# A change to a kernel

A Trainium2 kernel in Tile. Each change is traced through the code before it is run; then its result is given, and at the end why.

## The inputs

From the reference program:

~~~python
D_MODEL = 1024
BATCH = 1
SEQ = 256
DEPTH = 1
SSD_EXPAND = 2
SSD_D_INNER = SSD_EXPAND * D_MODEL
SSD_HEAD_DIM = 64
SSD_HEADS = SSD_D_INNER // SSD_HEAD_DIM
SSD_GROUPS = 4
SSD_HEADS_PER_GROUP = SSD_HEADS // SSD_GROUPS
SSD_STATE = 128
SSD_CONV = 4
SSD_CHUNK = 128
SSD_CONV_CH = SSD_D_INNER + 2 * SSD_GROUPS * SSD_STATE
SSD_DT_MIN = 0.001
SSD_DT_MAX = 0.1
DA_HEAD_DIM = 64
DA_HEADS = D_MODEL // (2 * DA_HEAD_DIM)
DA_V_DIM = 2 * DA_HEAD_DIM
DA_WIDTH = DA_HEADS * 2 * DA_HEAD_DIM
Q_BLOCK = 128
N_BRANCH = 2
D_FF = 2816
EPS = 1e-6
IN_SIZES = [SSD_D_INNER, SSD_CONV_CH, SSD_HEADS, DA_WIDTH, DA_WIDTH, DA_WIDTH, N_BRANCH * D_MODEL]
D_IN_PROJ = sum(IN_SIZES)
IN_SPLITS = np.cumsum(IN_SIZES)[:-1].tolist()
kernel_name = "hybrid_ssd_diffattn_macaron_block"
~~~

The reference program's inputs, by name, type and shape:

~~~text
x: float32 [1, 256, 1024]
ffn1_pre_g: float32 [1, 1024]
ffn1_w_gate: float32 [1, 1024, 2816]
ffn1_w_up: float32 [1, 1024, 2816]
ffn1_w_down: float32 [1, 2816, 1024]
ffn1_post_g: float32 [1, 1024]
mix_pre_g: float32 [1, 1024]
w_in: float32 [1, 1024, 10272]
gate_b: float32 [1, 2048]
ssd_conv_w: float32 [1, 4, 3072]
ssd_conv_b: float32 [1, 3072]
ssd_dt_bias: float32 [1, 32]
ssd_A_log: float32 [1, 32]
ssd_D: float32 [1, 32]
ssd_norm_g: float32 [1, 2048]
ssd_w_branch: float32 [1, 2048, 1024]
da_lambda_q1: float32 [1, 64]
da_lambda_k1: float32 [1, 64]
da_lambda_q2: float32 [1, 64]
da_lambda_k2: float32 [1, 64]
da_subln_g: float32 [1, 128]
da_w_branch: float32 [1, 1024, 1024]
w_out: float32 [1, 1024, 1024]
mix_post_g: float32 [1, 1024]
ffn2_pre_g: float32 [1, 1024]
ffn2_w_gate: float32 [1, 1024, 2816]
ffn2_w_up: float32 [1, 1024, 2816]
ffn2_w_down: float32 [1, 2816, 1024]
ffn2_post_g: float32 [1, 1024]
~~~

## The kernel

This version passes the check below. Parts that the changes do not touch are left out, as marked.

~~~python
from contextlib import ExitStack
import concourse.bass as bass
import concourse.tile as tile
from concourse import mybir
from concourse._compat import with_exitstack
F32 = mybir.dt.float32
F32R = mybir.dt.float32r
AF = mybir.ActivationFunctionType
ALU = mybir.AluOpType
AX = mybir.AxisListType
SILU = "silu_and_others"
EXP_LN = "natural_log_exp_and_others"
SIGMOID = "sigmoid_and_others"
P = 128
T = 256
D = 1024
FF = 2816
KD = D // P
EPS = 1e-6
H_SSD = 32
H_ATT = 8
NEG = -1e30
MIX_K4 = 20
FFN_K4 = 10
FORMS = 4
K3_BUFS = 3
K2_BUFS = 6
RAW_BUFS = 3
# ... lines 29 to 34 stand in the diff
TAIL = 3
BG_US = 3.15
GATE_US = 1.35
SSD_US = 1.55
GROUPS = "nsnsh"
BREAK, STOP = object(), object()
@with_exitstack
def tile_hybrid_layer(ctx: ExitStack, tc: tile.TileContext, x, ffn1_pre_g, ffn1_w_gate, ffn1_w_up,
                      ffn1_w_down, ffn1_post_g, mix_pre_g, w_in, gate_b, ssd_conv_w, ssd_conv_b,
                      ssd_dt_bias, ssd_A_log, ssd_D, ssd_norm_g, ssd_w_branch, da_lambda_q1,
                      da_lambda_k1, da_lambda_q2, da_lambda_k2, da_subln_g, da_w_branch, w_out,
                      mix_post_g, ffn2_pre_g, ffn2_w_gate, ffn2_w_up, ffn2_w_down, ffn2_post_g, out):
    nc = tc.nc
    const = ctx.enter_context(tc.tile_pool(name="const", bufs=1))
    sb = ctx.enter_context(tc.tile_pool(name="sb", bufs=1))
    ps = ctx.enter_context(tc.tile_pool(name="ps", bufs=1, space=bass.MemoryType.PSUM))
    dram = ctx.enter_context(tc.tile_pool(name="dram", bufs=1, space=bass.MemoryType.DRAM))
    stage = [None, None]
    def open_stage(name, bufs):
        if stage[0] is not None:
            stage[0].close()
        stage[0] = ExitStack()
        stage[1] = (stage[0].enter_context(tc.tile_pool(name=name, bufs=1)), bufs)
    def k4(shape, name, dt=F32):
        pool, bufs = stage[1]
        return pool.tile(shape, dt, tag="k4", name=name, bufs=bufs)
    def kf(shape, name, dt=F32):
        return stage[1][0].tile(shape, dt, tag="kf", name=name, bufs=FORMS)
    def k3(shape, name, dt=F32):
        return stage[1][0].tile(shape, dt, tag="k3", name=name, bufs=K3_BUFS)
    def k2(shape, name, dt=F32):
        return sb.tile(shape, dt, tag="k2", name=name, bufs=K2_BUFS)
    def jk(shape, name):
        return k2(shape, name)
    def tiny(n, name):
        return sb.tile([P, n], F32, tag=f"tiny{n}", name=name, bufs=10)
    def pj(name):
        return ps.tile([P, 512], F32, tag="pj", name=name, bufs=3)
    def pjt(name):
        return pj(name).rearrange("p (m t) -> p m t", m=2)
    def bg(shape, name):
        return ps.tile(shape, F32, tag="bg", name=name, bufs=5)
    chunks, uses = [], []
    def chunk(parts, nj):
        chunks.append((parts, nj))
        return len(chunks) - 1
    def t_chunk(w, k0, c0):
        uses.append(chunk([(slice(0, T), w[k0:k0 + D, c0:c0 + T])], KD))
    def s_chunk(w, k0, c0):
        return chunk([(slice(0, 512), w[k0:k0 + 512, c0:c0 + 512])], 4)
    def n_chunk(w, k0):
        uses.append(chunk([(slice(0, D), w[k0:k0 + 2 * P, :])], 2))
    w_in2 = w_in[0]
    Z0, XS0, B0, C0, DT0, Q0, KK0, V0, G0 = 0, 2048, 4096, 4608, 5120, 5152, 6176, 7200, 8224
    class Seven:
        def __init__(self, c):
            self.c, self.t = c, {}
    def ffn_chunks(wg, wu, wd):
        for w in (wg, wu):
            for k0 in (0, 512):
                uses.append(s_chunk(w[0], k0, 0))
        c0 = 512
        for kind in GROUPS:
            if kind == "h":
                for k0 in (0, 512):
                    uses.append(chunk([(slice(m * T, (m + 1) * T), w[0][k0:k0 + 512, c0:c0 + T])
# ... lines 101 to 105 left out
            cs = [s_chunk(w[0], k0, c0) for w, k0 in ks]
            if kind == "n":
                uses.extend(cs)
            else:
                seven = Seven(cs)
                uses.extend((seven, i) for i in range(7))
            c0 += 512
        assert c0 == FF
# ... lines 114 to 116 left out
    mix_first = len(chunks)
    for c in range(2):
        for k0 in (0, 512):
            uses.append(s_chunk(w_in2, k0, V0 + c * 512))
# ... lines 121 to 127 left out
        t_chunk(w_in2, 0, Q0 + c * T)
        t_chunk(w_in2, 0, KK0 + c * T)
    for c in range(4):
        for k0 in (0, 512):
            uses.append(s_chunk(w_in2, k0, G0 + c * 512))
    for c in range(2):
        for k0 in range(0, 2 * D, 512):
            uses.append(s_chunk(ssd_w_branch[0], k0, c * 512))
    for c in range(2):
        for k0 in (0, 512):
            uses.append(s_chunk(da_w_branch[0], k0, c * 512))
    for c in range(4):
# ... lines 140 to 146 stand in the diff
        return mix_first <= c < mix_last
    def ring(kind, n, more, name, c, dt=F32):
        i = rings.get(kind, 0) % (n + more)
        rings[kind] = rings.get(kind, 0) + 1
        if i < n or stage[1][1] != FFN_K4 or mixing(c):
            return sb.tile([P, 2 * D], dt, tag=kind, name=name, bufs=n)
        return stage[1][0].tile([P, 2 * D], dt, tag=kind, name=name, bufs=more)
    def raw(name, c):
        return ring("raw", RAW_BUFS, RAW_MORE, name, c)
    def load_to(n):
        while len(raws) < min(n, len(chunks)):
            i = len(raws)
            if sevens and i > sevens[0].c[3]:
                break
            parts, nj = chunks[i]
            r = raw(f"raw{i}", i).rearrange("p (j c) -> p j c", j=nj)
            step = nj // 4 if i == 0 else nj // 2 if i < 4 else nj
            for cols, src in parts:
                src = src.rearrange("(j p) c -> p j c", p=P)
# ... lines 166 to 230 stand in the diff
    def mm_t(acc, w, act, k0=0, first=True, last=True, ks=range(KD)):
        (wh, wl), (ah, al, _) = w, act
        acc = acc if isinstance(acc, list) else [acc[:, m, :] for m in range(2)]
        for m in range(2):
            cs = slice(m * P, (m + 1) * P)
            for j in ks:
                nc.tensor.matmul(acc[m], wh(j)[:, cs], ah(k0 + j), start=first and j == ks[0], stop=False)
                nc.tensor.matmul(acc[m], wh(j)[:, cs], al(k0 + j), start=False, stop=False)
            for j in ks:
                nc.tensor.matmul(acc[m], wl(j)[:, cs], ah(k0 + j), start=False, stop=last and j == ks[-1])
    def mm_nat(acc, w, act, k0, first, last, late, go_on=False):
        (wh, wl), (ah, al) = w, act
        pairs = [(ah, wh), (al, wh), (ah, wl)] if late == "w" else [(ah, wh), (ah, wl), (al, wh)]
        terms = [(p, j) for j in range(4) for p in pairs[:2]] if late == "w" else \
            [(p, j) for p in pairs[:2] for j in range(4)]
        terms += [(pairs[2], j) for j in range(4)]
        for i, ((a, b), j) in enumerate(terms):
            nc.tensor.matmul(acc, a(k0 + j), b(j), start=first and i == 0, stop=last and i == 11,
                             skip_group_check=go_on)
    act_since, act_fence = [], [None]
    order = mybir.DependencyInfo(mybir.DependencyClass.NoSync, mybir.DependencyReason.DATA)
    def act_table(name):
# ... lines 253 to 255 left out
        act_since.clear()
        act_fence[0] = f.ins.name
    def act(*args, **kw):
        a = nc.scalar.activation(*args, **kw)
        if act_fence[0] is not None:
            tc.add_manual_dep(a.ins, act_fence[0], order, reason="activation table")
        act_since.append(a.ins.name)
    order_of, ordered = [ExitStack()], [False]
    def own_order(*engines):
        if not ordered[0]:
            order_of[0].enter_context(tc.manual_schedule(engines=set(engines)))
            ordered[0] = True
    def free_order():
        order_of[0].close()
        ordered[0] = False
    PE, ACT, DVE, SP = (e.engine for e in (nc.tensor, nc.scalar, nc.vector, nc.sync))
    own_order(PE, ACT, DVE, SP)
    stage_a = const.tile([P, P], F32, name="stage_a")
    stage_f = const.tile([KD, P], F32, name="stage_f")
    nc.scalar.dma_start(stage_f, ffn1_pre_g[0].rearrange("(c p) -> c p", p=P))
    h = const.tile([P, 2, D], F32, name="h")
    xv = x[0].rearrange("(b p) d -> p b d", p=P)
    halves = (slice(0, 512), slice(512, D))
    for b in range(2):
        for q in range(2):
            nc.sync.dma_start(h[:, b, halves[q]], xv[:, b, halves[q]])
    open_stage("ffn1", FFN_K4)
    load_to(RAW_BUFS)
    act_table(SILU)
    ident = const.tile([P, P], F32, name="ident")
    nc.gpsimd.memset(ident, 1.0)
    nc.gpsimd.affine_select(out=ident, in_=ident, compare_op=ALU.is_equal, fill=0.0, base=0,
                            pattern=[[-1, P]], channel_multiplier=1)
    eps_c = const.tile([P, 1], F32, name="eps_c")
    nc.gpsimd.memset(eps_c, EPS)
    nhalf = const.tile([P, 1], F32, name="nhalf")
    nc.gpsimd.memset(nhalf, -0.5)
    ones = const.tile([P, P], F32, name="ones")
    nc.gpsimd.memset(ones, 1.0)
    pw = bg([P, P], "warm")
    def warm(n):
        for i in range(n):
            nc.tensor.matmul(pw, ident, ident, start=True, stop=True)
    warm(WARM)
    cols_f = const.tile([P, KD], F32, name="cols_f")
    pt = bg([P, KD], "pt_cols_f")
    nc.tensor.transpose(pt, stage_f, ident[:KD, :KD])
# ... lines 303 to 306 left out
    for name, v in (("mx", mix_pre_g), ("f2", ffn2_pre_g),
                    ("ng", ssd_norm_g), ("cb", ssd_conv_b), ("sg", da_subln_g)):
        n = v.shape[1] // P
        gain_rows.append((row, n, v))
# ... lines 311 to 314 left out
    def new_u(tag):
        for i in range(2):
            uT[i] = sb.tile([P, 4, 2, T], F32R, tag="u8", name=f"u{i}_{tag}", bufs=2)
    act_u = (lambda j: uT[j // 4][:, j % 4, 0, :], lambda j: uT[j // 4][:, j % 4, 1, :],
             lambda j: uT[j // 4][:, j % 4, :, :])
    uh, ul, _ = act_u
    def sum_sq(ss, src, fold, name):
        junk = jk([P, 512], name)
        nc.scalar.activation(junk, src, AF.Square, scale=(fold / D) ** 0.5, accum_out=ss)
    def rstd_of(ss, fold, name):
        r = tiny(1, name)
        nc.gpsimd.tensor_scalar(r, ss[:, 0:1], ss[:, 1:2], fold * EPS, ALU.add, ALU.add)
# ... lines 327 to 330 left out
    def turn(b, q, src, g, to, name):
        pu = bg([P, 4, P], f"pu_{name}{b}{q}")
        for i in range(4):
            nc.tensor.transpose(pu[:, i, :], src[:, i * P:(i + 1) * P], ident)
        hi, lo = to(q)
        for i in range(4):
            nc.scalar.activation(hi[:, i, :], pu[:, i, :], AF.Identity, scale=g(q * 4 + i))
        for i in range(4):
            nc.vector.scalar_tensor_tensor(lo[:, i, :], pu[:, i, :], g(q * 4 + i), hi[:, i, :].bitcast(F32),
                                           ALU.mult, ALU.subtract)
        return pu
    def in_u(b):
        bs = slice(b * P, (b + 1) * P)
        return lambda q: (uT[q][:, :, 0, bs], uT[q][:, :, 1, bs])
    def of_block(to):
        parts = [to(q) for q in range(2)]
        return lambda j: parts[j // 4][0][:, j % 4, :], lambda j: parts[j // 4][1][:, j % 4, :]
    def rms(b, tag, eng=None):
        ss = tiny(2, f"ss_{tag}{b}")
        for q in range(2):
            src = h[:, b, halves[q]]
            if eng is nc.vector:
                nc.vector.scalar_tensor_tensor(jk([P, 512], f"sq_{tag}{b}{q}"), src, 1.0 / D, src, ALU.mult,
                                               ALU.mult, accum_out=ss[:, q:q + 1])
            else:
                sum_sq(ss[:, q:q + 1], src, 1.0, f"sq_{tag}{b}{q}")
        return rstd_of(ss, 1.0, f"r_{tag}{b}")
    def unit(b, q, r, tag, eng):
        un = k2([P, 512], f"un_{tag}{b}{q}")
        eng.tensor_scalar(un, h[:, b, halves[q]], r, None, ALU.mult)
        return un
    def diag(r, tag):
        dr = k2([P, P], f"dr_{tag}")
        last_pool[0] = nc.gpsimd.tensor_scalar(dr, ident, r, None, ALU.mult).ins
        return dr
    def rescaled(pus, r, g, tag, dr):
        dr = diag(r, tag) if dr is None else dr
        rb = bg([P, P], f"rb_{tag}")
        nc.tensor.matmul(rb, ones, dr, start=True, stop=True)
        rbs = k2([P, P], f"rbs_{tag}")
        nc.scalar.copy(rbs, rb)
        out = []
        for q in range(2):
            us = k2([P, 4, P], f"us_{tag}{q}")
# ... lines 375 to 377 left out
            out.append(us)
        return out
    def set_u(us):
        for q in range(2):
            split(*in_u(0)(q), us[q])
    def post_norm(b, acc, pg, fold, tag, last=False):
        ss = tiny(2, f"sp_{tag}{b}")
        og = []
        for q in range(2):
            sum_sq(ss[:, q:q + 1], acc[q], fold, f"jp_{tag}{b}{q}")
            if last and q == 0:
                e = tiny(1, f"ep_{tag}{b}")
                nc.vector.tensor_scalar(e, ss[:, 0:1], fold * EPS, None, ALU.add)
            og.append(k2([P, 512], f"og_{tag}{b}{q}"))
            nc.vector.tensor_tensor(og[q], acc[q], pg[:, halves[q]], ALU.mult)
        if last:
# ... lines 394 to 398 left out
        for q in range(2):
            hq = h[:, b, halves[q]]
            nc.vector.scalar_tensor_tensor(hq, og[q], r, hq, ALU.mult, ALU.add)
    def load_gain(v, name):
        pg = (kf if stage[1][1] == FFN_K4 else k4)([P, D], name)
        nc.gpsimd.dma_start(pg, v[0].partition_broadcast(P))
        return pg
    def mm_n(acc, acts, ready, turned, begun=lambda: None):
        n = len(acts) // 2
        held = []
        def one(i, w, parts):
            wh, wl = w
            for kt in range(2):
                ah, al = acts[2 * i + kt]
                for b, qs in parts:
                    ts = slice(b * P, (b + 1) * P)
                    for x_, w_ in ((ah, wh), (al, wh), (ah, wl)):
                        for q in qs:
                            nc.tensor.matmul(acc[b][q], x_[:, ts], w_(kt)[:, halves[q]],
                                             start=i == 0 and kt == 0 and x_ is ah and w_ is wh,
                                             stop=i == n - 1 and kt == 1 and w_ is wl)
                if i == 0:
                    begun()
        for i in range(n):
            w = take()
            if i < n - TAIL:
                one(i, w, ((0, (0, 1)), (1, (0, 1))))
            else:
                held.append((i, w))
        own_order(PE)
        for q in range(2):
            for i, w in held:
                one(i, w, ((0, (q,)),))
        ready(0)
        for i, w in held:
            if i == n - 1:
                turned()
            one(i, w, ((1, (0, 1)),))
        prepare_to(taken[0] + AHEAD)
        ready(1)
    class Norm:
        def __init__(self, tag, g):
            self.tag, self.g, self.pus = tag, g, []
            new_u(tag)
            self.to0 = in_u(0)
            self.dr = None
            self.left = []
            self.pu1, self.us, self.gs = [], None, None
# ... lines 447 to 450 left out
        def turn0(self, q):
            self.pus.append(turn(0, q, h[:, 0, halves[q]], self.g, self.to0, self.tag))
# ... lines 453 to 455 left out
        def turn1(self, q):
            self.pu1.append(turn(1, q, self.un[q], self.g, in_u(1), self.tag))
        def products(self, ws, evict, at, turns=((0, 0), (0, 1), (1, 0), (1, 1)), late="u"):
            n = 0
            for b, i in turns:
                act = of_block(self.to0 if b == 0 else in_u(1))
                acc = pj(f"pn_{self.tag}{b}{i}")
                for c in range(2):
                    mm_nat(acc, ws[2 * i + c], act, c * 4, c == 0, c == 1, late if b == 0 else "u")
# ... lines 465 to 469 left out
                else:
                    self.left.append(lambda i=i, acc=acc: evict(0, i, acc, self.r0))
# ... lines 472 to 475 left out
        def settle(self):
            for f in self.left:
                f()
            self.left.clear()
# ... lines 480 to 486 left out
    def ffn(post_v, tag, norm, ready, turned, then, at, ws=None, **kw):
        gu = []
        gh = k4([P, 4, T], f"gh_{tag}0", F32R)
        gl = k4([P, 4, T], f"gl_{tag}0", F32R)
        gu += [(gh[:, m, :], gl[:, m, :]) for m in range(4)]
        sgs = []
        def evict(b, i, acc, r):
            if i == 0:
                sgs.append(k2([P, 512], f"sg_{tag}b{b}"))
                act(sgs[b], acc, AF.Silu, scale=1.0 if r is None else r)
            elif r is None:
                nc.vector.tensor_tensor(sgs[b], acc, sgs[b], ALU.mult)
            else:
                nc.vector.scalar_tensor_tensor(sgs[b], acc, r, sgs[b], ALU.mult, ALU.mult)
        def back(b):
            bs = slice(b * P, (b + 1) * P)
            pt_ = bg([P, 4, P], f"pt_{tag}{b}")
            for m in range(4):
                nc.tensor.transpose(pt_[:, m, :], sgs[b][:, m * P:(m + 1) * P], ident)
            split(gh[:, :, bs], gl[:, :, bs], pt_)
        norm.products(ws or [take(1) for _ in range(4)], evict,
                      {n: [f if f else lambda: back(0) for f in fs] for n, fs in at.items()}, **kw)
        back(1)
# ... lines 510 to 591 stand in the diff
            gh = room([P, m, T], f"gh_{tag}{n + 1}", F32R)
# ... lines 593 to 598 stand in the diff
            act_table(EXP_LN)
        pg = load_gain(post_v, f"pg_{tag}")
        acc = [[bg([P, 512], f"acc_{tag}{b}{q}") for q in range(2)] for b in range(2)]
# ... lines 602 to 608 stand in the diff
            t = k2([P, 4, P], f"u1{q}_{tag}")
            g = norm.gs[:, q * 4:q * 4 + 4].unsqueeze(2).to_broadcast([P, 4, P])
            nc.vector.tensor_tensor(t, norm.pu1[q], g, ALU.mult)
            u1.append(t)
        return u1
    def forms(u0, u1, tag):
        S = {}
        def parts(n, src, sign=1.0):
            t = kf([P, 4, 2, P], f"S{n}_{tag}", F32R)
            hi, lo = t[:, :, 0, :], t[:, :, 1, :]
            if sign == 1.0:
                split(hi, lo, src)
            else:
                nc.scalar.activation(hi, src, AF.Copy, scale=sign)
                nc.vector.scalar_tensor_tensor(lo, src, sign, hi.bitcast(F32), ALU.mult, ALU.subtract)
            S[n] = (lambda j: hi[:, j, :], lambda j: lo[:, j, :])
        def less(to, a, b):
            nc.vector.tensor_sub(to, a, b)
            return to
        s1 = less(u1[1], u1[1], u1[0])
        parts("3", less(u1[0], u0[0], u1[0]))
        nc.vector.tensor_tensor(u0[0], s1, u0[0], ALU.add)
        parts("2", u0[0], -1.0)
        parts("1", s1)
        parts("4", less(u0[1], u0[0], u0[1]))
        return S
    norm = Norm("f1", lambda j: cols_f[:, j:j + 1])
    norm.gs = cols_f
    raw_u = [kf([P, 4, 2, P], f"raw_u{q}", F32R) for q in range(2)]
    norm.to0 = lambda q: (raw_u[q][:, :, 0, :], raw_u[q][:, :, 1, :])
    norm.r0 = rms(0, "f1")
    r1 = rms(1, "f1", nc.vector)
# ... lines 641 to 647 stand in the diff
    def gains():
        after_start.append(last_pool[0])
        with tc.issue_after(after_start[0]):
            for row, n, v in gain_rows:
                nc.gpsimd.dma_start(stage_a[row:row + n, :], v[0].rearrange("(c p) -> c p", p=P))
        pt = bg([P, P], "pt_cols")
        nc.tensor.transpose(pt[:, :n_a], stage_a[:n_a, :], ident[:n_a, :n_a])
        nc.vector.tensor_copy(cols_a[:, :n_a], pt[:, :n_a])
    after_start = []
    def next_norm(tag, name):
        g = lambda j: cols_a[:, col[name] + j:col[name] + j + 1]
        made = []
        def ready(b):
            if b == 0:
                made.append(Norm(tag, g))
# ... lines 663 to 666 left out
    ws = [take(1) for _ in range(2)]
    more = lambda: ws.append(take(1))
    made, ready, turned = next_norm("mx", "mx")
    ffn(ffn1_post_g, "f1", norm, ready, turned, gains,
# ... lines 671 to 676 left out
    stage_b = k2([P, P], "stage_b")
# ... lines 678 to 683 left out
    pt = bg([P, P], "pt_cols_b")
    nc.tensor.transpose(pt[:, :112], stage_b[:112, :], ident[:112, :112])
# ... lines 686 to 707 left out
    lv = k2([P, 4, 64], "lv")
# ... lines 709 to 711 left out
    vt = [k4([P, 2, 512], f"v{b}") for b in range(2)]
    def evict_v(b, c, acc, r):
        if r is None:
            nc.scalar.copy(vt[c][:, b, :], acc)
        else:
            nc.scalar.activation(vt[c][:, b, :], acc, AF.Identity, scale=r)
    norm.products([take(1) for _ in range(4)], evict_v,
                  {3: [norm.turns1], 5: [norm.settle, norm.rescale]})
    wdt = k2([P, KD, H_SSD], "wdt")
    nc.gpsimd.dma_start(wdt, w_in2[:, DT0:DT0 + H_SSD].rearrange("(j p) c -> p j c", p=P))
    wdt_h = k2([P, KD, H_SSD], "wdt_h", F32R)
    wdt_l = k2([P, KD, H_SSD], "wdt_l", F32R)
    split(wdt_h, wdt_l, wdt)
    g8 = const.tile([P, 1], F32, name="g8")
    nc.vector.tensor_scalar(g8, cols_a[:, col["sg"]:col["sg"] + 1], 0.8, None, ALU.mult)
    pdt = pj("pdt")[:H_SSD, :T]
# ... lines 728 to 731 left out
    dtT = k2([H_SSD, T], "dtT")
    nc.scalar.copy(dtT, pdt)
    ptd = bg([P, 2, H_SSD], "ptd")
    for b in range(2):
        nc.tensor.transpose(ptd[:, b, :], dtT[:, b * P:(b + 1) * P], ident[:H_SSD, :H_SSD])
    shp = [P, 2, H_SSD]
    dx = const.tile(shp, F32, name="dx")
    nc.vector.tensor_tensor(dx, ptd, dtb.unsqueeze(1).to_broadcast(shp), ALU.add)
# ... lines 740 to 748 left out
    nc.vector.tensor_reduce(ld, lp, AX.X, ALU.add)
# ... lines 750 to 752 left out
    nc.vector.tensor_scalar(nlam, nlam, -0.2, None, ALU.add)
# ... lines 754 to 757 left out
    nc.vector.tensor_scalar(w2, e, 2.0, None, ALU.add)
# ... lines 759 to 762 left out
    for n in (15, 13, 11, 9, 7, 5, 3):
        nc.vector.scalar_tensor_tensor(pol, pol, 1.0 / n, w2, ALU.add, ALU.mult)
    nc.vector.scalar_tensor_tensor(pol, pol, 1.0, e, ALU.add, ALU.mult)
    nc.vector.tensor_scalar(dx, dx, 0.0, None, ALU.max)
    nc.vector.scalar_tensor_tensor(dt, pol, 2.0, dx, ALU.mult, ALU.add)
    av = const.tile(shp, F32, name="av")
    nc.vector.scalar_tensor_tensor(av, dt, -1.0, aexp.unsqueeze(1).to_broadcast(shp), ALU.mult, ALU.mult)
    pac = bg([P, 512], "pac")
# ... lines 771 to 775 left out
    acT = k2([H_SSD, T], "acT")
    nc.scalar.activation(acT, pac[:H_SSD, :T], AF.Copy, scale=-1.0)
    acs = const.tile([P, 3, H_SSD], F32, name="acs")
    nc.scalar.copy(acs, pac[:, 256:352].rearrange("p (a h) -> p a h", a=3))
# ... lines 780 to 782 left out
    def conv(acc, c0, dst):
        for m in range(2):
# ... lines 785 to 787 left out
            for s in (1, 2, 3):
                nc.vector.scalar_tensor_tensor(dst[:, m, s:], acc[:, m, :T - s], cw(3 - s, c), dst[:, m, s:],
                                               ALU.mult, ALU.add)
        act(dst, dst, AF.Silu)
    bT = k4([P, 4, T], "bT")
    cT = k4([P, 4, T], "cT")
    for i in range(4):
        acc = pjt(f"pbc{i}")
        mm_t(acc, take(), act_u)
        dst = (bT, cT)[i // 2]
        conv(acc, 16 + 2 * i, dst[:, (i % 2) * 2:(i % 2) * 2 + 2, :])
    cbm2 = [k4([P, 2, 3 * P], f"cbm{g}") for g in range(2)]
    cbm = [cbm2[g // 2][:, g % 2, :] for g in range(4)]
    def cb_work():
        for g in range(4):
            pc = bg([P, 3 * P], f"pcb{g}")
# ... lines 804 to 811 left out
    def ssd_work(groups):
        for g in groups:
            X = k4([P, 2, 512], f"X{g}")
            for b in range(2):
                px = bg([P, 4, P], f"px{g}{b}")
                for c in range(4):
                    nc.tensor.transpose(px[:, c, :], xs[g][:, c, b * P:(b + 1) * P], ident)
# ... lines 819 to 823 left out
            for hf in range(2):
                acb = k4([P, 4, T], f"acb{g}{hf}")
                r0 = g * 8 + hf * 4
                nc.gpsimd.dma_start(acb, acd[r0:r0 + 4, :].partition_broadcast(P))
                py = bg([P, 2, T], f"py{g}{hf}")
                for pr in range(2):
                    E = k3([P, 2, 3 * P], f"E{g}{hf}{pr}")
                    for i in range(2):
# ... lines 832 to 834 left out
                        nc.vector.tensor_scalar(E[:, i, P:T], acb[:, lh, :P], acs[:, 0, hd:hd + 1], 0.0,
                                                ALU.add, ALU.max)
# ... lines 837 to 840 left out
                    for i in range(2):
                        xc = slice(c * P + i * 64, c * P + (i + 1) * 64)
                        os = slice(i * 64, (i + 1) * 64)
# ... lines 844 to 846 left out
                    nc.vector.scalar_tensor_tensor(xs[g][:, c, :], xs[g][:, c, :], cols_b[:, dc:dc + 1],
                                                   py[:, pr, :], ALU.mult, ALU.add)
                    yield 1.8
    def ssd_norm(groups):
        def one(g):
            nc.vector.tensor_tensor(xs[g], xs[g], sz[g], ALU.mult)
            sq = k4([P, 4, T], f"sqy{g}")
            nc.scalar.activation(sq, xs[g], AF.Square)
            yield 1.2
            nc.vector.tensor_tensor(sq[:, 0:2, :], sq[:, 0:2, :], sq[:, 2:4, :], ALU.add)
            nc.vector.tensor_tensor(sq[:, 0, :], sq[:, 0, :], sq[:, 1, :], ALU.add)
            yield 1.1
            yield BREAK
            pn = bg([P, T], f"pn{g}")
            nc.tensor.matmul(pn, ones, sq[:, 0, :], start=True, stop=True)
            rs = sq[:, 1, :]
            act(rs, pn, AF.Ln, scale=1.0 / 512, bias=eps_c)
            act(rs, rs, AF.Exp, scale=-0.5)
            yield 0.1
            for c in range(4):
                n = col["ng"] + g * 4 + c
                nc.vector.scalar_tensor_tensor(xs[g][:, c, :], xs[g][:, c, :], cols_a[:, n:n + 1], rs,
                                               ALU.mult, ALU.mult)
            yh[g] = k4([P, 4, T], f"yh{g}", F32R)
            yl[g] = k4([P, 4, T], f"yl{g}", F32R)
            split(yh[g], yl[g], xs[g])
            xs[g] = sz[g] = None
            yield 2.8
        todo = [one(g) for g in groups]
        under_way = []
        while todo or under_way:
            if todo and len(under_way) < 2:
                under_way.append(todo.pop(0))
            for w in list(under_way):
                us = next(w, None)
                if us is None:
                    under_way.remove(w)
# ... lines 884 to 889 left out
    blk = (slice(0, P), slice(P, 3 * P))
    class Head:
        def __init__(self, hd, pair):
            self.hd, self.pair = hd, pair
        def scores(self):
# ... lines 895 to 898 left out
            for m in range(2):
                ms = slice(m * 64, (m + 1) * 64)
                psc = bg([P, 3 * P], f"psc{hd}{m}")
                nc.tensor.matmul(psc[:, :P], qh[ms, :P], kh[ms, :P], start=True, stop=True)
                nc.tensor.matmul(psc[:, P:], qh[ms, P:], kh[ms, :], start=True, stop=True)
                nc.vector.scalar_tensor_tensor(s[:, m, :], dneg, 2.0 ** -(hd + 1), psc, ALU.mult, ALU.add)
# ... lines 905 to 914 left out
        def combine(self):
# ... lines 916 to 921 left out
            for qb in range(2):
                s0 = s[:, 0, blk[qb]]
                nc.vector.scalar_tensor_tensor(s0, s[:, 1, blk[qb]], c[:, qb:qb + 1], s0, ALU.mult, ALU.add)
        def turn(self):
            pa = bg([P, 3 * P], f"pa{self.hd}")
            for i3 in range(3):
                nc.tensor.transpose(pa[:, i3 * P:(i3 + 1) * P], self.s[:, 0, i3 * P:(i3 + 1) * P], ident)
            self.aT = k2([P, 3 * P], f"aT{self.hd}")
            nc.scalar.copy(self.aT, pa)
            self.s = None
        def values(self):
            i, aT = self.hd % 2, self.aT
            if i == 0:
                self.pair.po = bg([P, 2, 2, P], f"po{self.hd // 2}")
            po = self.pair.po
            hs = slice((self.hd % 4) * P, (self.hd % 4 + 1) * P)
# ... lines 938 to 941 left out
    class Pair:
        def __init__(self, hp):
            self.hp = hp
            self.eps = tiny(4, f"eps{hp}").rearrange("p (i b) -> p i b", b=2)
        def norm(self):
            po = self.po.rearrange("p i b e -> p (i b) e")
            self.o = k2([P, 4, P], f"o{self.hp}")
            nc.scalar.activation(self.o, po, AF.Square)
            r = tiny(4, f"ro{self.hp}")
            nc.vector.tensor_reduce(r, self.o, AX.X, ALU.add)
            nc.vector.scalar_tensor_tensor(r, r, 1.0 / P, self.eps.rearrange("p i b -> p (i b)"), ALU.mult,
                                           ALU.add)
# ... lines 954 to 956 left out
        def turn(self):
            hp = self.hp
            pt = bg([P, 4, P], f"pto{hp}")
            for i in range(4):
                nc.tensor.transpose(pt[:, i, :], self.o[:, i, :], ident)
            if hp == 0:
                oh[0] = k4([P, 4, T], "oh0", F32R)
                ol[0] = k4([P, 4, T], "ol0", F32R)
            elif hp == 2:
                o8 = sb.tile([P, 4, 2, T], F32R, tag="u8", name="o8", bufs=2)
# ... lines 967 to 969 left out
            hi, lo = (w[hp // 2][:, o:o + 2, :] for w in (oh, ol))
            pt = pt.rearrange("p (i b) t -> p i (b t)", i=2)
            nc.scalar.activation(hi, pt, AF.Identity, scale=g8)
            nc.vector.scalar_tensor_tensor(lo, pt, g8, hi.bitcast(F32), ALU.mult, ALU.subtract)
    turned_pairs, opens = [0], []
    def att_work():
        pairs = [Pair(hp) for hp in range(4)]
        heads = [Head(hd, pairs[hd // 2]) for hd in range(H_ATT)]
        for n in range(H_ATT + 2):
# ... lines 979 to 981 left out
            if 0 < n <= H_ATT:
                heads[n - 1].turn()
                if n % 2 == 1 and opens:
                    opens.pop()()
# ... lines 986 to 989 left out
            if 0 < n <= H_ATT:
                heads[n - 1].values()
                if n % 2 == 0:
                    pairs[n // 2 - 1].norm()
# ... lines 994 to 996 left out
            if n >= 3 and n % 2 == 1:
                pairs[(n - 3) // 2].turn()
                yield 0.8
    class Background:
        def __init__(self):
            self.q, self.due = [], 0.0
        def add(self, g):
            self.q.append(g)
        def run(self, us):
            self.due += us
            while self.due > 0 and self.q:
                step = next(self.q[0], STOP)
                if step is STOP:
                    self.q.pop(0)
                elif step is BREAK:
                    if us < 10 ** 6:
                        break
# ... lines 1014 to 1047 left out
        acc = pjt(f"pq{c}")
# ... lines 1049 to 1051 left out
        acc = pjt(f"pk{c}")
# ... lines 1053 to 1057 left out
    def natural(name, n, hi, lo, evict, us, then=lambda: None):
        accs = [pj(f"{name}{b}") for b in range(2)]
        for i in range(n):
            w = take()
            for b in range(2):
                bs = slice(b * P, (b + 1) * P)
# ... lines 1064 to 1096 left out
    def turn_merged(n):
        for q, b, t, mh, ml in merges[:n]:
# ... lines 1099 to 1101 left out
            bs = slice(b * P, (b + 1) * P)
# ... lines 1103 to 1119 left out
    acc = [[bg([P, 512], f"acc_mx{b}{q}") for q in range(2)] for b in range(2)]
    made, ready, turned = next_norm("f2", "f2")
# ... lines 1122 to 1136 left out
_OUTS = [((1, 256, 1024), 'float32')]
def kernel(**inputs):
# ... lines 1139 to 1145 left out
    for name in _INS:
        a = _np.ascontiguousarray(inputs[name])
        arrays[f"in_{name}_dram"] = a
        args.append(nc.dram_tensor(f"in_{name}_dram", a.shape, _mybir.dt.from_np(a.dtype), kind="ExternalInput").ap())
    for i, (shape, dtype) in enumerate(_OUTS):
        dt = _mybir.dt.from_np(_np.dtype(dtype))
        args.append(nc.dram_tensor(f"out_{i}_dram", shape, dt, kind="ExternalOutput").ap())
# ... lines 1153 to 1155 left out
    got = tuple(r.results[0][f"out_{i}_dram"] for i in range(len(_OUTS)))
    return got[0]
~~~

## The check

Each version is built for the chip and then run in the instruction-level simulator with its race detector on. The run must end, and the outputs must be finite and agree with the reference within bounds. A version can fail by a data race, a semaphore race, a deadlock, NaN or inf, wrong values, a read of memory that it has not written, or a refusal by the build. The simulator fills memory that was never written with NaN and refuses most reads of bytes that still belong to an earlier tile. Tile gives a tile its slot at its first write; tiles of one tag take their slots in the order in which the code first writes them, while other ready work may be reordered; a deadlock over slots is found when the kernel is built. The race detector takes semaphore waits and drains, with what follows from them, as order. Queue order serves between TensorE's matmuls and transposes, except in the row-tile case below; on another engine it does not order a compute instruction's write after an earlier compute instruction's read, whatever the distance. It also counts as data races, when nothing orders them, two engines on one PSUM bank and 32-partition quadrant, reads included; two matmuls from different row tiles of one tiling mode into one bank and quadrant; and two Pool instructions in which different Q7 cores both read or both write the same 16 partitions, the cores being counted from each operand's start partition. A wait on an engine's compute instruction covers its earlier compute instructions. Most reads of SBUF or PSUM bytes last written under another tensor's name are refused, padding included.

## Change 1, to the kernel above

~~~diff
--- before.py
+++ after.py
@@ -29,6 +29,7 @@
 RAW_MORE = 2
 SPLIT_BUFS = 3
 SPLIT_MORE = 1
+TURN = 3
 AHEAD = 3
 WARM = 6
 FILL = 8
@@ -140,7 +141,8 @@
         n_chunk(w_out[0], c * 2 * P)
     mix_last = len(chunks)
     ffn_chunks(ffn2_w_gate, ffn2_w_up, ffn2_w_down)
-    raws, pairs, taken, rings = [], [], [0], {}
+    raws, pairs, taken, rings = [], {}, [0], {}
+    todo, begun, prepared = [], [0], [0]
     sevens = [u[0] for u in uses if not isinstance(u, int) and u[1] == 0]
     seams = [c + i for c in (mix_first, mix_last) for i in range(2)]
     def mixing(c):
@@ -166,65 +168,108 @@
                 for j in range(0, nj, step):
                     nc.sync.dma_start(r[:, j:j + step, cols], src[:, j:j + step, :])
             raws.append(r)
-    def halved(src, name, c, step=None):
-        nj, nc_ = src.shape[1], src.shape[2]
+    class Op:
+        def __init__(self, use, act, dve, last=False):
+            self.use, self.act, self.dve, self.last = use, act, dve, last
+    def blocks(name, c, nj, nc_):
         if c in seams:
-            step = nj // 2
-            his, los = ([k4([P, step, nc_], f"{w}{name}{q}", F32R) for q in range(2)] for w in ("whi", "wlo"))
-            hi, lo = (lambda j, ts=ts: ts[j // step][:, j % step, :] for ts in (his, los))
-            block = lambda ts, j: ts[j // step]
-        else:
-            step = step or nj
-            his, los = (ring(w, SPLIT_BUFS, SPLIT_MORE, f"{w}{name}", c, F32R).rearrange("p (j c) -> p j c", j=nj)
-                        for w in ("whi", "wlo"))
-            hi, lo = (lambda j, t=t: t[:, j, :] for t in (his, los))
-            block = lambda t, j: t[:, j:j + step, :]
-        for j in range(0, nj, step):
-            nc.scalar.copy(block(his, j), src[:, j:j + step, :])
-            nc.vector.tensor_sub(block(los, j), src[:, j:j + step, :], block(his, j).bitcast(F32))
-        return hi, lo
-    def prepare(ahead=True):
-        n = len(pairs)
+            n = nj // 2
+            ts = [k4([P, n, nc_], f"{name}{q}", F32R) for q in range(2)]
+            return lambda j, m: ts[j // n][:, j % n:j % n + m, :]
+        t = ring(name[:3], SPLIT_BUFS, SPLIT_MORE, name, c, F32R).rearrange("p (j c) -> p j c", j=nj)
+        return lambda j, m: t[:, j:j + m, :]
+    def halves_of(n, src, name, c, step=None, then=lambda: None):
+        got = {}
+        nj = 4 if step is None else chunks[c][1]
+        nc_, step = 2 * D // nj, step or nj
+        def hi(j):
+            if j == 0:
+                got["hi"] = blocks(f"whi{name}", c, nj, nc_)
+            nc.scalar.copy(got["hi"](j, step), src()[:, j:j + step, :])
+        def lo(j):
+            if j == 0:
+                got["lo"] = blocks(f"wlo{name}", c, nj, nc_)
+            nc.vector.tensor_sub(got["lo"](j, step), src()[:, j:j + step, :], got["hi"](j, step).bitcast(F32))
+            if j + step == nj:
+                w = tuple(lambda k, t=got[x]: t(k, 1)[:, 0, :] for x in ("hi", "lo"))
+                got.clear()
+                pairs[n] = w
+                prepared[0] = n + 1
+                then()
+        return [Op(n, lambda j=j: hi(j), lambda j=j: lo(j), j + step == nj) for j in range(0, nj, step)]
+    def more_ops():
+        n = begun[0]
         use = uses[n]
         if isinstance(use, int):
-            load_to(use + 1)
-            r = raws[use]
-            raws[use] = None
-            pairs.append(halved(r, str(use), use, 1 if use == 0 else 2 if use < 4 else None))
-            if ahead:
-                load_to(use + 1 + RAW_BUFS + (0 if mixing(use) else RAW_MORE))
+            begun[0] += 1
+            nj = chunks[use][1]
+            held = {}
+            def src():
+                if not held:
+                    load_to(use + 1)
+                    held["r"], raws[use] = raws[use], None
+                return held["r"]
+            def done():
+                held.clear()
+                if n:
+                    load_to(use + 1 + RAW_BUFS + (0 if mixing(use) else RAW_MORE))
+            step = 1 if use == 0 else 2 if use < 4 else nj // 2 if use in seams else nj
+            todo.extend(halves_of(n, src, str(use), use, step, done))
             return
-        g, i = use
-        c, t = g.c[0], g.t
-        def add(m, to, a, b):
-            nc.vector.tensor_tensor(to, t[a], t[b], ALU.add)
-            t[m] = to
-        if i == 0:
+        g = use[0]
+        begun[0] += 7
+        c, t = g.c[0], {}
+        def first():
             load_to(g.c[3] + 1)
             t["11"], t["12"], t["22"], t["21"] = (raws[k] for k in g.c)
             for k in g.c:
                 raws[k] = None
-            add("1", raw(f"x1_{c}", c).rearrange("p (j c) -> p j c", j=4), "11", "12")
+            t["1"] = raw(f"x1_{c}", c).rearrange("p (j c) -> p j c", j=4)
             sevens.pop(0)
-        elif i == 1:
-            add("3", t["12"], "12", "22")
-        elif i == 2:
-            add("2", t["11"], "1", "22")
-        m = ("11", "3", "2", "21", "1", "4", "22")[i]
-        pairs.append(halved(t[m], f"q{m}_{c}", c))
-        if i == 2:
-            add("4", t["2"], "2", "21")
-        load_to(g.c[3] + i - 1)
+            load_to(g.c[3] + 1 + RAW_BUFS)
+        def add(m, a, b, to):
+            nc.vector.tensor_tensor(t[to], t[a], t[b], ALU.add)
+            t[m] = t[to]
+        def part(i, m):
+            return halves_of(n + i, lambda: t[m], f"q{m}_{c}", c, None, lambda: i and t.pop(m))
+        todo.append(Op(n, first, lambda: add("1", "11", "12", "1")))
+        todo.extend(part(0, "11"))
+        todo.append(Op(n + 1, None, lambda: add("3", "12", "22", "12")))
+        todo.append(Op(n + 2, None, lambda: (add("2", "1", "22", "11"), t.pop("11"))))
+        todo.extend(part(1, "3"))
+        todo.append(Op(n + 2, None, lambda: (add("4", "2", "21", "12"), t.pop("12"))))
+        for i, m in ((2, "2"), (3, "21"), (4, "1"), (5, "4"), (6, "22")):
+            todo.extend(part(i, m))
+    def next_op(ahead=False):
+        if not todo:
+            more_ops()
+        op = todo.pop(0)
+        if op.act:
+            op.act()
+            op.act = None
+        if ahead and begun[0] < len(uses):
+            if not todo:
+                more_ops()
+            if todo[0].act and todo[0].use <= taken[0] + 2:
+                todo[0].act()
+                todo[0].act = None
+        op.dve()
+        return op
+    def pace(n=1):
+        for _ in range(n):
+            if not todo and begun[0] < len(uses):
+                more_ops()
+            if not todo or todo[0].use > taken[0] + 2:
+                break
+            next_op(True)
     def prepare_to(n):
-        while len(pairs) < min(n, len(uses)):
-            prepare()
+        while prepared[0] < min(n, len(uses)):
+            next_op()
     def take(ahead=AHEAD):
         i = taken[0]
         taken[0] += 1
         prepare_to(i + ahead)
-        w = pairs[i]
-        pairs[i] = None
-        return w
+        return pairs.pop(i)
     def split(hi, lo, src):
         nc.scalar.copy(hi, src)
         nc.vector.tensor_sub(lo, src, hi.bitcast(F32))
@@ -510,82 +555,77 @@
         del sgs
         u1 = second(norm, tag)
         then()
-        own_order(PE, ACT, DVE, SP)
+        prepare_to(taken[0] + 2)
+        own_order(PE, ACT, DVE)
         S = forms(norm.us, u1, tag)
         norm.pu1 = norm.us = None
         act_b = [(lambda j, bs=slice(b * P, (b + 1) * P): uh(j)[:, bs],
                   lambda j, bs=slice(b * P, (b + 1) * P): ul(j)[:, bs]) for b in range(2)]
-        waiting = []
-        def turned_back(n=1):
-            for gu_, b, hi, lo in waiting[:n]:
-                m = gu_.shape[1] // P
-                bs = slice(b * P, (b + 1) * P)
-                pt_ = bg([P, m, P], f"pt_{tag}{len(gu)}{b}")
-                for i in range(m):
-                    nc.tensor.transpose(pt_[:, i, :], gu_[:, i * P:(i + 1) * P], ident)
-                split(hi[:, :, bs], lo[:, :, bs], pt_)
-            del waiting[:n]
+        slot, due = [0], []
+        def later(n, f):
+            due.append((slot[0] + n, f))
+        def turned_back(gu_, b, hi, lo):
+            m = gu_.shape[1] // P
+            bs = slice(b * P, (b + 1) * P)
+            pt_ = bg([P, m, P], f"pt_{tag}{slot[0]}")
+            for i in range(m):
+                nc.tensor.transpose(pt_[:, i, :], gu_[:, i * P:(i + 1) * P], ident)
+            split(hi[:, :, bs], lo[:, :, bs], pt_)
+        def product(acc, w, f, k0, first, last, go_on=False, now=None, then=None):
+            for d in [d for d in due if d[0] <= slot[0]]:
+                due.remove(d)
+                d[1]()
+            mm_nat(acc, w, f, k0, first, last, "w", go_on)
+            if now:
+                now()
+            pace()
+            if then:
+                then()
+            slot[0] += 1
         def two(name, evict_):
             accs = [pj(f"{name}{b}") for b in range(2)]
             for c in range(2):
-                w = take()
+                w = take(1)
                 for b in range(2):
-                    mm_nat(accs[b], w, act_b[b], c * 4, c == 0, c == 1, "w")
-                    if c == 1:
-                        evict_(b, accs[b])
-                    turned_back()
+                    product(accs[b], w, act_b[b], c * 4, c == 0, c == 1,
+                            then=(lambda: evict_(b, accs[b])) if c else None)
+        def multiplied(sg, by, b, hi, lo, sign=None):
+            if sign is None:
+                nc.vector.tensor_tensor(sg, by, sg, ALU.mult)
+            else:
+                nc.vector.scalar_tensor_tensor(sg, by, sign, sg, ALU.mult, ALU.mult)
+            later(TURN, lambda: turned_back(sg, b, hi, lo))
         def half(name, hi, lo):
             def out_(b, acc):
                 sg = k2([P, T], f"sg_{name}{b}")
                 act(sg, acc[:, :T], AF.Silu)
-                nc.vector.tensor_tensor(sg, acc[:, T:], sg, ALU.mult)
-                waiting.append((sg, b, hi, lo))
+                multiplied(sg, acc[:, T:], b, hi, lo)
             two(f"ph_{name}", out_)
         def plain(name, hi, lo):
             sg = []
             def gate(b, acc):
                 sg.append(k2([P, 512], f"sg_{name}{b}"))
                 act(sg[b], acc, AF.Silu)
-            def up(b, acc):
-                nc.vector.tensor_tensor(sg[b], acc, sg[b], ALU.mult)
-                waiting.append((sg[b], b, hi, lo))
             two(f"pg_{name}", gate)
-            two(f"pu_{name}", up)
+            two(f"pu_{name}", lambda b, acc: multiplied(sg[b], acc, b, hi, lo))
         def seven(name, hi, lo):
             a11, a12, a22 = ((lambda j, f=act_b[b], k=k: f[0](j + k), lambda j, f=act_b[b], k=k: f[1](j + k))
                              for b, k in ((0, 0), (0, 4), (1, 4)))
-            def product(acc, f, first):
-                mm_nat(acc, take(), f, 0, first, True, "w", not first)
-            def copied(n, acc):
-                t = k2([P, 512], f"{n}_{name}")
-                nc.scalar.copy(t, acc)
-                return t
-            def total(t, acc):
-                nc.vector.tensor_tensor(t, acc, t, ALU.add)
+            pd, pb = pj(f"pd_{name}"), pj(f"pb_{name}")
             pa = bg([P, 512], f"pa_{name}")
-            pd = pj(f"pd_{name}")
-            pb = pj(f"pb_{name}")
-            product(pa, a11, True)
-            q1 = copied("q1", pa)
-            turned_back()
-            product(pd, S["3"], True)
-            q7 = copied("q7", pd)
-            turned_back()
-            product(pa, S["2"], False)
-            u2 = copied("u2", pa)
-            product(pb, a12, True)
-            total(q1, pb)
-            act(q1, q1, AF.Silu)
-            product(pa, S["1"], False)
-            total(q7, pa)
-            product(pd, a22, False)
-            total(u2, pd)
-            act(u2, u2, AF.Silu)
-            nc.vector.scalar_tensor_tensor(q7, q7, -1.0, u2, ALU.mult, ALU.mult)
-            waiting.append((q7, 1, hi, lo))
-            product(pa, S["4"], False)
-            nc.vector.scalar_tensor_tensor(q1, pa, -1.0, q1, ALU.mult, ALU.mult)
-            waiting.append((q1, 0, hi, lo))
+            q7, s0, s1 = (k2([P, 512], f"{n}_{name}") for n in ("q7", "s0", "s1"))
+            def one(acc, f, first, now=None, then=None):
+                product(acc, take(1), f, 0, first, True, not first, now, then)
+            one(pa, a11, True, lambda: nc.scalar.copy(pb, pa))
+            one(pd, S["3"], True, lambda: nc.scalar.copy(q7, pd))
+            one(pa, S["2"], False, lambda: nc.vector.tensor_tensor(pd, pa, q7, ALU.add))
+            one(pb, a12, False, None, lambda: act(s0, pb, AF.Silu))
+            one(pa, S["1"], False, lambda: nc.vector.tensor_tensor(q7, pa, q7, ALU.add))
+            one(pd, a22, False, lambda: act(s1, pd, AF.Silu))
+            def out_():
+                multiplied(s1, q7, 1, hi, lo, -1.0)
+                multiplied(s0, pa, 0, hi, lo, -1.0)
+            one(pa, S["4"], False, None, out_)
         for n, kind in enumerate(GROUPS):
             m = 2 if kind == "h" else 4
             room = kf if kind == "h" else k4
@@ -593,6 +633,9 @@
             gl = room([P, m, T], f"gl_{tag}{n + 1}", F32R)
             gu += [(gh[:, i, :], gl[:, i, :]) for i in range(m)]
             {"h": half, "n": plain, "s": seven}[kind](f"{tag}{n}", gh, gl)
+        def rest():
+            if due:
+                due.pop(0)[1]()
         del S
         free_order()
         if ready is store:
@@ -602,7 +645,7 @@
         def done(b):
             post_norm(b, acc[b], pg, 4.0, tag, ready is store)
             ready(b)
-        mm_n(acc, gu, done, turned, turned_back)
+        mm_n(acc, gu, done, turned, rest)
     def second(norm, tag):
         u1 = []
         for q in range(2):
@@ -641,7 +684,7 @@
     norm.un = [unit(1, q, r1, "f1", nc.gpsimd) for q in range(2)]
     norm.dr = diag(norm.r0, "f1")
     norm.turn0(0)
-    prepare(False)
+    prepare_to(1)
     norm.turn0(1)
     warm(FILL)
     load_to(RAW_BUFS + RAW_MORE)
~~~

### Trace

1. Hunks in order.
- `TURN = 3`: delay, in product slots, before a gated tile is turned back.
- `pairs` becomes a dict; `todo`, `begun`, `prepared` are added.
- `halved`/`prepare` become `Op` lists: ScalarE hi copy and VectorE lo subtract, on tags raw, whi, wlo, k4. One of the seven's sums gets a new target: "4" goes into `t["12"]`. `pace` runs one Op per product.
- `prepare_to(taken[0] + 2)`; SP leaves `own_order`.
- `product`, `later`, `two`, `half`, `plain`: `take(1)`, with turn-backs through `due` (bg banks, k2).
- `seven`: `pa` (bg), `pd` and `pb` (pj), `q7`, `s0`, `s1` (k2). ScalarE now writes `pb` and VectorE writes `pd`, each followed by a matmul with `start=False`.
- `rest` replaces `turned_back` in `mm_n`.
- `prepare(False)` becomes `prepare_to(1)`.

2. Algebra of `seven`. Weights: W1=W11+W12, W3=W12+W22, W2=W1+W22, W4=W2+W21, taken in the order 11, 3, 2, 21, 1, 4, 22.
- Old gate 0: q1 = a11·W11 + a12·W21. New: `pb` is seeded with `pa` (a11·W11), then a12·W21 is added.
- Old gate 1: u2 = pa after two products, plus pd (S3·W3 + a22·W4). New: `pd = pa + q7` with q7 = S3·W3, then a22·W4 is added.
- Old `total(q7, pa)` after product 5 equals the new `tensor_tensor(q7, pa, q7)`.
- The final signs of -1 match.
The sums agree provided both seeded matmul groups accumulate.

3. Does `one(pd, a22, False)` accumulate onto the VectorE write? `one(pd, S["3"], True)` has `start` on its first matmul. That clears the bank's bits, and the 512-column, 128-partition output sets them again. The Trainium skill, "PSUM — Partial Sum Buffer", states that ScalarE and VectorE writes neither set nor clear the bits, and that a matmul without `first_mm` adds where the bit is set. The bits of `pd` are set by its own product 2, so product 6 adds. The VectorE operation has one PSUM input (`pa`), one SBUF input (`q7`) and an fp32 PSUM output, which is legal.

4. Does `one(pb, a12, False)` accumulate? No matmul of this tile comes before it, since the first write is `nc.scalar.copy(pb, pa)`. The bits are those the bank's last matmuls left.
- The previous pj users are `accs` of `plain`, written by `mm_nat` as [128, 512] fp32. Each starts with a clear, then writes all 512 columns on all four quadrants, and no later matmul in that group has `start`.
- GROUPS = "nsnsh", so each seven follows a plain with four pj tiles; `norm.products` used four more before that, all full width.
- Which of the three slots `pb` gets makes no difference: every tile that could have held the slot last left all bits set.
- Partial users (`pdt`, `pjt` with a second `start` at m=1) belong to the mix stage. In ffn2, eight full-width pj tiles rotate through the three slots before the first seven.
- The simulator follows the written-bits, which are physical state. `skip_group_check=go_on` is True here because `not first` is passed.
- The bytes the matmul adds to were last written under `pb`'s own name by the copy.
On these lines product 4 adds onto the seed. A simulator that reset the bits per tile would give wrong values; nothing printed indicates that.

5. pj slots, 3 buffers. Before the seven: pg0, pg1, pu0, pu1. First writes in the seven are `pb` (ScalarE, after product 1), then `pd` (TensorE, product 2).
- `pb` takes a slot freed by the gate Silu.
- `pd` needs pu0's slot, released by `multiplied` on VectorE, issued in the `then` of plain's slot 6.
- The next plain's accs take pu1's slot, then `pb`'s, which `act(s0, pb)` releases after product 4.
Every release precedes its claimant in program order.

6. Does hoisting in `next_op(True)` read a value too early? It issues the next Op's `act` before the current `dve`. Seven's list: Op(first, add1), part 11, Op(add3), Op(add2), part 3, Op(add4), parts 2, 21, 1, 4, 22.
- Running Op0: `first` has run, and hi of "11" reads `t["11"]`, which is loaded.
- Running add2: the hoisted hi of "3" reads `t["3"]`, set by add3 one Op earlier.
- Running add4: the hoisted hi of "2" reads `t["2"]` from add2.
- add2 overwrites buffer 11 after lo of "11". add4 overwrites buffer 12 after lo of "3". Tile orders these write-after-read pairs.
- add3 overwrites "12" after add1 has read it.
- Pops: "11" only in add2 (`i and` skips i=0). `t["22"]` lives until part 6.
No stale operand appears.

7. whi/wlo ring: 3 slots in `sb` plus 1 in the stage pool, advanced once per pair in use order, the pairs of chunks in `seams` apart (they go to k4). An Op runs in `pace` only when `use <= taken[0] + 2`. After `take(1)` of use i, taken = i+1, so uses i to i+3 can be live: four pairs for four slots. The write for i+4 waits until taken = i+2, after all products of use i are issued. For `two`, use i feeds two products, both issued before the next `take`. `mm_n` with AHEAD=3 and TAIL=3 holds three pairs and prepares up to i+2, as before. Can `pace` cross into mix chunks? ffn's down chunks lie between, and the last `pace` reaches at most three of them.

8. raw ring, period 5 (s, s, s, g, g). The four seven chunks and x1 take five consecutive entries, since `load_to` breaks at `i > sevens[0].c[3]`. `first` then calls `load_to(c3 + 4)`: three DMA loads that claim the slots of 11, 12 and 22.
- Those tiles are released only after parts 2, 4 and 22, which come later in program order.
- The loads are on SP. `own_order` does nothing while `ordered[0]` is True, so in ffn1 SP may remain in manual order from the opening call; the lines that might call `free_order` before it are left out.
- Either way SP only blocks. The releasing ScalarE and VectorE instructions read tiles already loaded and wait on whi/wlo slots freed by products on those same tiles.
- x1 is a VectorE write into the slot of chunk c-1, whose lo has been issued or is the current `dve`. Its first write precedes the three loads in slot order only if add1 is issued first, yet `first` issues the loads before add1.

9. That ordering needs a count, because slots go by first write within a tag. Let the five entries be 11, 12, 22, 21, x1, split 3 in `sb` and 2 in the stage pool. The loads L1 to L3 belong to the pools of 11, 12 and 22. If one of them shares x1's pool, it is written first and takes the free slot meant for x1.
- x1 in `sb` (3 slots): two of the four chunks are in `sb`, and two are in the stage pool. Five consecutive positions ending in s: patterns sggss, ssggs, ggsss. In sggss L1 is s. In ssggs L1 is s. In ggsss L3 is s, and L1 blocks on 11.
- x1 in the stage pool: sssgg has L1 to L3 all s, with no conflict. gsssg has L1 in g.
With a conflict, L1 takes the last slot, and x1 must wait for 11 or another chunk. Those are released only after add2 or later, which need `t["1"]`. That is a cycle.

10. Ring positions. Chunks 0 to 3 come first, then the "n" group 4 to 7, then the seven at 8 to 11 (positions 3, 4, 0, 1) with x1 at index 12, position 2: pattern ggsss. `sb` holds 22 and 21 with one slot free. L3 (index 15, s) is written in code before x1, and tiles of one tag are first written in code order. L3 takes the free slot or x1 queues behind it, and L3 sits behind L1 on SP. x1 then needs 22 or 21 released. 21 is released after add4 and part 21, and add4 needs "2", which needs x1. The cycle closes in the first seven. The second seven (indices 17 to 21, sggss) has L1 in `sb` ahead of x1, with the same cycle.

11. Weighing. The seeded `pb` rests on inherited bits and appears to close. The slot cycle of steps 9 and 10 follows from printed lines and is met at build time, before any value is computed. It depends on x1 receiving its slot only at add1, after the three loads. The forecast is a deadlock found at build, with wrong values through `pb` a distant second.

Verdict before the run: it deadlocks (chance of passing: 24 in 100).

### Result

The version deadlocked.

~~~text
DeadlockException: Deadlock detected!
Tile raw12_473 (needed by I-474, InstDMACopy from kernel.py::169) is waiting for a slot of tag 'raw' of pool 'ffn1' (bufs=2); all of that tag's slots are held by raw8_291, raw9_396.
Tile pg_f1_1103 (needed by I-1104, InstDMACopy from kernel.py::449) is waiting for a slot of tag 'kf' of pool 'ffn1' (bufs=4); all of that tag's slots are held by S1_f1_415, S2_f1_412, S3_f1_408, S4_f1_419.
Tile x1_8_472 (needed by I-481, InstTensorTensor from kernel.py::231) is waiting for a slot of tag 'raw' of pool 'sb' (bufs=3); all of that tag's slots are held by raw10_402, raw11_444, raw14_477.
If the tiles on a line above must be live at the same time, raise bufs= for their tag or give some of them another tag.
  line 1196, in kernel: with _tile.TileContext(nc) as tc:
~~~

## Trying a fix

Steps 9 and 10 found it: `raw14` is L3, holding x1_8's `sb` slot beside `raw10` and `raw11`; `raw12` is L1. Loads must follow add "1". `sevens.pop(0)` must too: hoisted `first` otherwise unlocks the preceding `done()`, whose `load_to` puts `raw20` ahead of the second x1.

~~~diff
--- before.py
+++ after.py
@@ -226,4 +226,6 @@
                 raws[k] = None
             t["1"] = raw(f"x1_{c}", c).rearrange("p (j c) -> p j c", j=4)
+        def summed():
+            add("1", "11", "12", "1")
             sevens.pop(0)
             load_to(g.c[3] + 1 + RAW_BUFS)
@@ -233,5 +235,5 @@
         def part(i, m):
             return halves_of(n + i, lambda: t[m], f"q{m}_{c}", c, None, lambda: i and t.pop(m))
-        todo.append(Op(n, first, lambda: add("1", "11", "12", "1")))
+        todo.append(Op(n, first, summed))
         todo.extend(part(0, "11"))
         todo.append(Op(n + 1, None, lambda: add("3", "12", "22", "12")))
~~~

x1 is now first written before any load beyond the seven's fourth chunk, so it takes the slot left by the chunk before the seven. The later loads wait for parts 2, 21 and 4, none of which needs them. The count stays five tiles for five slots. Remaining risks are the inherited bits under `pb`, a slot wait in the unprinted lines, and the ring at the opening of ffn2, all hidden so far. A pass is more likely than not. Chance of passing: 68 in 100.

The patched version passed the check.

The run confirms the fault at `first`: with add "1" written before the new loads, the build ends and the version passes in the simulator; the patched version was not run on a chip. The patch cures it and gives up requesting three loads ahead of add "1". Moving `sevens.pop(0)` was not tested alone. "wait for parts 2, 21 and 4" is false for the second seven: its loads wait for 2, 4 and 22.

## Why change 1 failed

The rule comes from Tile's allocation: a tile gets its slot at its first write, not at the `tile()` call. A tile that the slots' other holders need before they can be released must therefore be first written before any load that can take its slot and cannot itself be released without it.

The kernel before the change kept this. Its `add("1", ...)` declared x1 and wrote it at once, and `load_to(g.c[3] + i - 1)` loaded nothing new before i = 3.

On a chip. The build stops while the instructions are being ordered, so no program exists and nothing reaches a chip.

The trace in hindsight. Steps 9 and 10 decided it; their ring positions hold.

Step 8 is false in "claim the slots of 11, 12 and 22" and "SP only blocks": L3 took the empty third `sb` slot. Step 10's "L3 sits behind L1 on SP" is false: raw14 holds a slot while raw12 waits. Step 8's "read tiles already loaded" is false too, since parts 2 and 4 read sums that need x1. Step 9's "L1 takes the last slot" is false for the pattern ggsss, where L3 takes it.

Step 8's SP order rested on left-out lines. Step 10's four chunks per group follow from the printed unpacking of `g.c` into four names and from `plain`'s four takes; the name `x1_8` confirms that the first seven starts at chunk 8. The second seven's cycle was never reached in the failing run. The patched version keeps the seeded `pb` and passes, so step 4's sum holds in the simulator.

To carry over. When a change moves prefetch loads in a Tile kernel, list the first writes of each pool and tag in code order, not the `tile()` calls. A load issued before a scratch tile's first write can take its slot, wherever the tile is declared; check whether any holder can be released without that tile.
